# A change to a kernel

A Trainium2 kernel in raw Bass for eight cores. Each change is traced through the code before it is run; then its result is given, and at the end why.

## The inputs

From the reference program:

~~~python
D_MODEL = 1024
BATCH = 8
SEQ = 2048
DEPTH = 1
HEAD_DIM = 64
N_Q_HEADS = 8
N_KV_HEADS = 2
GROUP = N_Q_HEADS // N_KV_HEADS
WINDOW = 128
BLOCK = 128
ATTN_WIDTH = N_Q_HEADS * HEAD_DIM
KV_WIDTH = N_KV_HEADS * HEAD_DIM
CONV_CHANNELS = 512
CONV_GROUPS = 8
CONV_WIDTH = 31
N_BRANCHES = 2
Q_OFF = 0
K_OFF = Q_OFF + ATTN_WIDTH
V_OFF = K_OFF + KV_WIDTH
GLU_OFF = V_OFF + KV_WIDTH
GATE_OFF = GLU_OFF + 2 * CONV_CHANNELS
IN_WIDTH = GATE_OFF + N_BRANCHES * D_MODEL
D_FF = int(math.ceil(8 * D_MODEL / 3 / 256)) * 256
EPS = 1e-5
NEG = -1e30
kernel_name = "hybrid_swa_sink_conformer_conv_gated"
def setup_inputs(seed: int = 0) -> dict:
    key = jax.random.key(seed)
    ks = jax.random.split(key, 20)
    L, D, C = DEPTH, D_MODEL, CONV_CHANNELS
    nrm = lambda k, shape, fan_in: jax.random.normal(k, shape, jnp.float32) * fan_in ** -0.5
    gain = lambda k, shape: 1.0 + 0.01 * jax.random.normal(k, shape, jnp.float32)
    small = lambda k, shape: 0.01 * jax.random.normal(k, shape, jnp.float32)
    return {
        "x": jax.random.normal(ks[0], (BATCH, SEQ, D), jnp.float32),
        "g_mix_norm": gain(ks[1], (L, D)),
        "w_in": nrm(ks[2], (L, D, IN_WIDTH), D),
        "b_in": small(ks[3], (L, IN_WIDTH)),
        "sinks": 0.5 * jax.random.normal(ks[4], (L, N_Q_HEADS), jnp.float32),
        "conv_w": nrm(ks[5], (L, CONV_WIDTH, C), CONV_WIDTH),
        "conv_b": small(ks[6], (L, C)),
        "ln_g": gain(ks[7], (L, C)),
        "ln_b": small(ks[8], (L, C)),
        "w_attn_proj": nrm(ks[9], (L, ATTN_WIDTH, D), ATTN_WIDTH),
        "w_conv_proj": nrm(ks[10], (L, C, D), C),
        "b_conv_proj": small(ks[11], (L, D)),
        "w_out": nrm(ks[12], (L, D, D), D),
        "g_ffn_norm": gain(ks[13], (L, D)),
        "w_ffn_in": nrm(ks[14], (L, D, 2 * D_FF), D),
        "w_ffn_down": nrm(ks[15], (L, D_FF, D), D_FF),
        "g_final": gain(ks[16], (D,)),
    }
~~~

## The kernel

This version passes the check below. Parts that the changes do not touch are left out, as marked.

~~~python
from contextlib import ExitStack
import numpy as np
import concourse.bass as bass
import concourse.mybir as mybir
from concourse.bass_utils import run_bass_kernel_spmd
F32 = mybir.dt.float32
BF16 = mybir.dt.bfloat16
I32 = mybir.dt.int32
AF = mybir.ActivationFunctionType
ALU = mybir.AluOpType
NCORES = 8
D = 1024
T = 2048
NTT = 16
NTG = 4
HD = 64
NQH = 8
ATTN_W = 512
CC = 512
CW = 31
Q_OFF = 0
K_OFF = 512
V_OFF = 640
GLU_OFF = 768
GATE_OFF = 1792
IN_W = 3840
DFF = 2816
NFF = 22
EPS = 1e-5
SCALE = HD ** -0.5
FF_GROUPS = [5, 5, 6, 6]
NRING = 14
MORD = [(c, g) for c in range(3) for g in range(2)] + [(c, 2) for c in range(3)] + [(3, g) for g in range(3)] \
    + [(c, 3) for c in range(4)] + [(c, g) for c in range(4, 8) for g in range(4)]
FORD = [(f, g) for f in range(2) for g in range(3)] + [(f, 3) for f in range(2)] \
    + [(f, g) for f in range(2, NFF) for g in range(4)]
NORMS = {n: 8 + n for n in range(8)}
NMW = 24
NRW = NMW + 2 * NFF
class Arena:
    def __init__(self, t, nbytes):
        self.t = t
        self.nbytes = nbytes
        self.off = 0
    def region(self, nbytes):
        o = self.off
        self.off += (nbytes + 31) // 32 * 32
        assert self.off <= self.nbytes, self.off
        return o
    def f32(self, off, n):
        assert off % 4 == 0 and off + 4 * n <= self.nbytes, (off, n)
        return self.t[:, off // 4: off // 4 + n]
    def bf16(self, off, n):
        assert off % 4 == 0 and n % 2 == 0 and off + 2 * n <= self.nbytes, (off, n)
        return self.t[:, off // 4: off // 4 + n // 2].bitcast(BF16)
    def i32(self, off, n):
        return self.t[:, off // 4: off // 4 + n].bitcast(I32)
def build_program():
    nc = bass.Bass("TRN2", target_bir_lowering=False)
    stack = ExitStack()
    def din(name, shape):
        return nc.dram_tensor(name, list(shape), F32, kind="ExternalInput").ap()
# ... lines 63 to 79 left out
    out_d = nc.dram_tensor("out", [T, D], F32, kind="ExternalOutput").ap()
    z_d = nc.dram_tensor("z_scratch", [4, 128, 32 + T], BF16, kind="Internal").ap()
    ARENA_BYTES = 211968
    arena_t = stack.enter_context(nc.sbuf_tensor("arena", [128, ARENA_BYTES // 4], F32))
    A = Arena(arena_t, ARENA_BYTES)
    GBC = A.region(4096)
    IDENT = A.region(256)
    IDF = A.region(64 * 4)
    ONES = A.region(256)
    NROW = 50
    CST = A.region(64 * 4)
    BVBC = A.region(128 * 4)
    SINK = A.region(8 * 4)
    SSO = A.region(48 * 4)
    RSTDO = A.region(48 * 4)
    EPSB = A.region(32)
    EM = A.region(64)
    MH = A.region(32)
    WCOL = A.region(16 * 8 * 4)
    DEN = A.region(16 * 4)
    JUNK = A.region(32)
    HT = A.region(32768)
    AC = A.region(32768)
    WAB = A.region(28672)
    XR = A.region(16384)
    XN = A.region(8192)
    QKVZ = A.region(4096 + 4096 + 4160 + 4352)
    QT1 = A.region(4096)
    ZS = A.region(17408)
    WS = A.region(8192)
    PT = A.region(8192 + 3072)
    TN = A.region(4096)
    LNR = A.region(8192 + 4096 + 4096 + 4096 + 4096)
# ... lines 113 to 127 left out
    hT = A.bf16(HT, 8 * T).rearrange("p (c t) -> p c t", c=8)
    attnT = A.bf16(AC, 4 * T).rearrange("p (c t) -> p c t", c=4)
    convT = A.bf16(AC + 16384, 4 * T).rearrange("p (c t) -> p c t", c=4)
    wqkv = A.bf16(WAB, 8 * 768).rearrange("p (k m) -> p k m", k=8)
# ... lines 132 to 136 left out
    kT = A.bf16(QKVZ + 4096, T)
    v_aug = A.bf16(QKVZ + 8192, 16 * 2 * 65).rearrange("p (n g d) -> p n g d", n=16, g=2)
    ZPAD = 32
    zT = A.bf16(QKVZ + 12352, 2 * 512).rearrange("p (c t) -> p c t", c=2)
    zpad = A.bf16(QKVZ + 12352 + 2048, 4 * 32).rearrange("p (c t) -> p c t", c=4)
    ZSW = 544
    zs = [A.bf16(ZS + 4352 * i, 4 * ZSW).rearrange("p (g t) -> p g t", g=4) for i in range(4)]
    wS = A.bf16(WS, 16 * 8 * 32).rearrange("p (g m c) -> p g m c", g=16, m=8)
    ptb = A.bf16(PT, 2 * 2048).rearrange("p (s w g q) -> p s w g q", s=2, w=2, g=2)
# ... lines 146 to 163 left out
    def mT(c):
        return (mTa if c < 4 else mTb)[:, c % 4, :]
# ... lines 166 to 168 left out
    x2 = [A.f32(o, 1024) for o in x2_off]
    xn_f = A.bf16(HT, 1024)
    lo_f = A.f32(HT + 4096, 512)
    actT = A.bf16(XR, 6 * T).rearrange("p (f t) -> p f t", f=6)
    wd_sb = [A.bf16(o, 6 * 1024).rearrange("p (f n) -> p f n", f=6) for o in (ZS, LNR)]
    sgt = A.f32(LNR + 12288, 2 * 512).rearrange("p (b t) -> p b t", b=2)
    ps_t = stack.enter_context(nc.psum_tensor("ps", [128, 8 * 512], F32))
    ps = [ps_t[:, 512 * i:512 * (i + 1)] for i in range(8)]
# ... lines 177 to 179 left out
    R_CB, R_LG, R_LB, R_BCP = 30, 34, 38, 42
    B_K, B_GA, B_GB, B_G0, B_G1 = 4, 6, 10, 14, 22
    def col(i):
        return cst[:, i:i + 1]
    def sem(name):
        return stack.enter_context(nc.semaphore(name))
# ... lines 186 to 198 left out
    p_q, p_k, p_v, p_s, p_pv, p_aT = (sem("p_" + n) for n in ("q", "k", "v", "s", "pv", "aT"))
    p_gb, p_ga, p_c, p_lm, p_lq = (sem("p_" + n) for n in ("gb", "ga", "c", "lm", "lq"))
    p_g0, p_ya, p_g1, p_yc = (sem("p_" + n) for n in ("g0", "ya", "g1", "yc"))
    p_o, p_h2, p_fg, p_fu, p_fd = (sem("p_" + n) for n in ("o", "h2", "fg", "fu", "fd"))
    a_sq, a_rt, a_hT, a_sink, a_exp, a_aT = (sem("a_" + n) for n in ("sq", "rt", "hT", "sink", "exp", "aT"))
# ... lines 204 to 206 left out
    v_gbc, v_w32, v_em, v_cst, v_wc, v_ap, v_hT = (sem("v_" + n) for n in ("gbc", "w32", "em", "cst", "wc", "ap", "hT"))
    v_q, v_k, v_v, v_dn, v_pn, v_tn1, v_z = (sem("v_" + n) for n in ("q", "k", "v", "dn", "pn", "tn1", "z"))
    v_ybf, v_mn, v_stB, v_stA, v_aff, v_cv = (sem("v_" + n) for n in ("ybf", "mn", "stB", "stA", "aff", "cv"))
    v_e2, v_e3, v_m, v_o, v_ap2 = (sem("v_" + n) for n in ("e2", "e3", "m", "o", "ap2"))
    v_act, v_d, v_frc, v_flo = (sem("v_" + n) for n in ("act", "d", "frc", "flo"))
    g_c, g_w32z, g_vone, g_zpad, g_diag = (sem("g_" + n) for n in ("c", "w32z", "vone", "zpad", "diag"))
    g_rs, g_sel, g_ln, g_g1, g_rs2, g_fhi = (sem("g_" + n) for n in ("rs", "sel", "ln", "g1", "rs2", "fhi"))
    C_SS, C_EPS, C_MH, C_ONESF, C_IOTA, C_ID, C_IDF, C_ONES = range(1, 9)
    def si(n, w):
        return 0 if n == 0 else 2 * n - (1 if w == 1 else 0)
    midx = {u: i for i, u in enumerate(MORD)}
    fidx = {u: i for i, u in enumerate(FORD)}
    ring_at = []
    count = [0] * NRING
    for i in range(NRW):
        count[i % NRING] += 32 if i < NMW and i % 3 == 0 else 16
        ring_at.append(count[i % NRING])
    def f_first(gi):
        return sum(FF_GROUPS[:gi])
    bank_of = {}
    freed = [None] * 8
    turn = [0, 4, 4]
    block = stack.enter_context(nc.Block())
    @block.tensor
    def _(pe):
        def claim(b, sem_, value):
            if freed[b] is not None:
                pe.wait_ge(*freed[b])
            freed[b] = (sem_, value)
        def bank(name, sem_, value):
            b = turn[1] + turn[0] % turn[2]
            turn[0] += 1
            claim(b, sem_, value)
            bank_of[name] = b
            return ps[b]
        def h_wait(tg):
            pe.wait_ge(v_hT, 4 * tg + 4)
            pe.wait_ge(a_hT, 4 * tg + 4)
        def proj(out, lhs, tg):
            for k in range(8):
                ins = pe.matmul(out=out, lhsT=lhs(k), rhs=hT[:, k, tg * 512:(tg + 1) * 512], start=k == 0, stop=k == 7)
            return ins
        def q_mm(out, k, h, tg):
            for g in range(2):
                ins = pe.matmul(out=out[64 * g:64 * g + 64, :], lhsT=wqkv[:, k, 256 * g + 64 * h:256 * g + 64 * h + 64],
                                rhs=hT[:, k, tg * 512:(tg + 1) * 512], start=k == 0, stop=k == 7,
                                tile_position=(0, 64 * g))
            return ins
        def hT_tile(tt):
            pe.wait_ge(v_ap, tt + 1)
            for hh in range(2):
                if tt < 4:
                    claim(2 * tt + hh, v_hT if hh == 0 else a_hT, tt + 1)
                    bank_of["hT", tt, hh] = 2 * tt + hh
                else:
                    bank(("hT", tt, hh), v_hT if hh == 0 else a_hT, tt + 1)
                o = ps_bf[bank_of["hT", tt, hh]]
                for c in range(4):
                    ins = pe.transpose(out=o[:, c * 128:(c + 1) * 128],
                                       in_=xn[:, tt % 4, (4 * hh + c) * 128:(4 * hh + c + 1) * 128], identity=ident)
                ins.then_inc(p_hT, 1)
        def k_unit(tg):
            o = bank(("k", tg), v_k, tg + 1)
            proj(o, lambda k: wqkv[:, k, 512:640], tg).then_inc(p_k, 1)
        def v_unit(tg):
            o = bank(("v", tg), v_v, tg + 1)
            for j in range(4):
                tt = 4 * tg + j
                for k in range(8):
                    ins = pe.matmul(out=o[:, j * 128:(j + 1) * 128], lhsT=hT[:, k, tt * 128:(tt + 1) * 128],
                                    rhs=wqkv[:, k, 640:768], start=k == 0, stop=k == 7)
            ins.then_inc(p_v, 1)
        def q_unit(tg, h):
            o = bank(("q", tg, h), v_q, 4 * tg + h + 1)
            for k in range(8):
                ins = q_mm(o, k, h, tg)
            ins.then_inc(p_q, 1)
        def scores(n, w):
            tg, kb = n // 4, n - 1 + w
            i = si(n, w)
            if w == 1 and n % 4 == 0:
                pe.wait_ge(v_q, 4 * tg + 4)
                pe.wait_ge(v_k, tg + 1)
            claim(0, a_exp, i + 1)
            claim(1, a_exp, i + 1)
            for g in range(2):
                rows = slice(64 * g, 64 * g + 64)
                ins = pe.matmul(out=ps[g], lhsT=kT[rows, kb * 128:(kb + 1) * 128],
                                rhs=qT[tg % 2][rows, :, (n % 4) * 128:(n % 4 + 1) * 128], start=True, stop=True)
            ins.then_inc(p_s, 1)
        def pv(n):
            s = n % 2
            pe.wait_ge(g_sel, si(n, 0) + 1)
            if n % 4 == 0:
                pe.wait_ge(g_vone, 1)
                pe.wait_ge(v_v, n // 4 + 1)
            claim(2, v_pn, n + 1)
            claim(3, v_pn, n + 1)
            for g in range(2):
                for i in range(4):
                    o = ps[2 + g][:, i * 65:(i + 1) * 65]
                    if n > 0:
                        pe.matmul(out=o, lhsT=ptb[:, s, 0, g, i * 128:(i + 1) * 128], rhs=v_aug[:, n - 1, g, :],
                                  start=True, stop=False)
                    ins = pe.matmul(out=o, lhsT=ptb[:, s, 1, g, i * 128:(i + 1) * 128], rhs=v_aug[:, n, g, :],
                                    start=n == 0, stop=True)
            ins.then_inc(p_pv, 1)
        def aT_block(n):
            pe.wait_ge(v_pn, n + 1)
            bank(("aT", n), a_aT, n + 1)
            o = ps_bf[bank_of["aT", n]]
            for c in range(4):
                ins = pe.transpose(out=o[:, c * 128:(c + 1) * 128], in_=attn_tm[:, n % 3, c * 128:(c + 1) * 128],
                                   identity=ident)
            ins.then_inc(p_aT, 1)
        def glu_b(t, u):
            o = bank(("gb", t, u), a_tanh, 4 * t + u + 1)
            for k in range(8):
                if t == 0 and u == 0 and k % 2 == 0:
                    pe.wait_ge(d_glu[k // 2], 32)
                ins = pe.matmul(out=o, lhsT=wglu[:, k, 512 + 128 * u:640 + 128 * u], rhs=hT[:, k, t * 512:(t + 1) * 512],
                                start=k == 0, stop=k == 7)
            ins.then_inc(p_gb, 1)
        def glu_a(t, u):
            o = bank(("ga", t, u), v_z, 4 * t + u + 1)
            proj(o, lambda k: wglu[:, k, 128 * u:128 * u + 128], t).then_inc(p_ga, 1)
        def conv(t, c):
            pe.wait_ge(d_fill[c], 64 * (t + 1))
            pe.wait_ge(g_diag, 4 * c + 4)
            o = bank(("c", t, c), a_csq, 4 * t + c + 1)
            for m in range(8):
                for cg in range(4):
                    ins = pe.matmul(out=o[32 * cg:32 * (cg + 1), :], lhsT=wS[:, 4 * c + cg, m, :],
                                    rhs=zs[c][:, cg, 4 * m:4 * m + 512], start=m == 0, stop=m == 7,
                                    tile_position=(0, 32 * cg))
            ins.then_inc(p_c, 1)
        def ln_sums(t):
            pe.wait_ge(g_c, C_ONES)
            pe.wait_ge(v_ybf, 4 * t + 4)
            o = bank(("lm", t), v_mn, 2 * t + 1)
            for c in range(4):
                ins = pe.matmul(out=o, lhsT=ones_bf, rhs=ybf[:, c, :], start=c == 0, stop=c == 3)
            ins.then_inc(p_lm, 1)
            pe.wait_ge(a_csq, 4 * t + 4)
            o = bank(("lq", t), v_stB, t + 1)
            for c in range(4):
                ins = pe.matmul(out=o, lhsT=ones_bf, rhs=ysq[:, c, :], start=c == 0, stop=c == 3)
            ins.then_inc(p_lq, 1)
        pe.wait_ge(g_c, C_ONESF)
        pe.wait_ge(d_grow, 16)
        for hh in range(2):
            claim(hh, v_gbc, hh + 1)
            pe.matmul(out=ps[hh], lhsT=onesf, rhs=grow[:, 512 * hh:512 * (hh + 1)], start=True, stop=True).then_inc(p_gbc, 1)
        pe.wait_ge(g_c, C_ID)
        for tt in range(4):
            hT_tile(tt)
        pe.wait_ge(g_c, C_IDF)
        pe.wait_ge(d_brow, 16 * 7)
        claim(3, v_cst, 1)
        pe.transpose(out=ps[3][:, 0:NROW], in_=brow, identity=identf[0:NROW, 0:NROW]).then_inc(p_cst, 1)
        h_wait(0)
        for h in range(4):
            claim(h, v_q, 4)
            bank_of["q", 0, h] = h
        o_k = bank(("k", 0), v_k, 1)
        for k in range(8):
            pe.wait_ge(d_qkv[k], 16)
            for h in range(4):
                ins = q_mm(ps[h], k, h, 0)
                if k == 7:
                    ins.then_inc(p_q, 1)
            ins = pe.matmul(out=o_k, lhsT=wqkv[:, k, 512:640], rhs=hT[:, k, 0:512], start=k == 0, stop=k == 7)
        ins.then_inc(p_k, 1)
        v_unit(0)
        pe.wait_ge(v_w32, 1)
        claim(2, v_wc, 1)
        selv = ident[0:32, 0:32].rearrange("p (m q) -> p m q", q=4)
        for G in range(16):
            for jj in range(4):
                ins = pe.matmul(out=ps[2][32 * jj:32 * (jj + 1), 8 * G:8 * (G + 1)],
                                lhsT=w32b[:, 32 * G:32 * (G + 1)], rhs=selv[:, :, jj],
                                start=True, stop=True, tile_position=(0, 32 * jj))
        ins.then_inc(p_wc, 1)
        scores(0, 1)
        hT_tile(4)
        hT_tile(5)
        scores(1, 1)
        hT_tile(6)
        hT_tile(7)
        pv(0)
        scores(1, 0)
        h_wait(1)
        k_unit(1)
        q_unit(1, 0)
        aT_block(0)
        q_unit(1, 1)
        scores(2, 1)
        pv(1)
        q_unit(1, 2)
        scores(2, 0)
        q_unit(1, 3)
        aT_block(1)
        v_unit(1)
        scores(3, 1)
        for t in range(NTG):
            for u in range(4):
                n = 4 * t + u
                if t >= 1:
                    scores(n, 1)
                if 1 <= t < 3 and u == 3:
                    q_unit(t + 1, 2)
                if u == 0:
                    h_wait(t)
                glu_b(t, u)
                if n == 0:
                    pv(2)
                    scores(3, 0)
                if t >= 1:
                    pv(n - 1)
                    scores(n, 0)
                if 1 <= t < 3 and u == 3:
                    q_unit(t + 1, 3)
                glu_a(t, u)
                if n - 1 in NORMS:
                    hT_tile(NORMS[n - 1])
                if t >= 1:
                    if u == 0 and t >= 2:
                        ln_sums(t - 2)
                    if u == 1 and t < 3:
                        h_wait(t + 1)
                        k_unit(t + 1)
                        q_unit(t + 1, 0)
                        q_unit(t + 1, 1)
                    if u == 2 and t < 3:
                        v_unit(t + 1)
# ... lines 442 to 483 left out
        def h2_tile(tt):
            pe.wait_ge(v_ap2, tt + 1)
            bank(("h2", tt), a_h2, tt + 1)
            o = ps_bf[bank_of["h2", tt]]
            for c in range(8):
                ins = pe.transpose(out=o[:, c * 128:(c + 1) * 128], in_=xn[:, tt % 4, c * 128:(c + 1) * 128],
                                   identity=ident)
            ins.then_inc(p_h2, 1)
        for tt in range(NTT):
            if tt % 4 == 0:
                pe.wait_ge(v_m, midx[7, tt // 4] + 1)
            for fh in range(2):
                if tt == 0:
                    pe.wait_ge(d_wo[fh], 16)
                o = bank(("o", tt, fh), v_o, 2 * tt + fh + 1)
                for k in range(8):
# ... lines 500 to 504 left out
        for gi, nf in enumerate(FF_GROUPS):
            f0 = f_first(gi)
            for j in range(4 * f0, 4 * (f0 + nf)):
# ... lines 508 to 515 left out
                if tg == 0:
                    pe.wait_ge(d_ring[rg], ring_at[ig])
                o = bank(("fg", j), a_si, j + 1)
                proj(o, lambda k: ring[rg][:, k, :], tg).then_inc(p_fg, 1)
                if tg == 0:
                    pe.wait_ge(d_ring[ru], ring_at[iu])
                o = bank(("fu", j), v_act, j + 1)
                proj(o, lambda k: ring[ru][:, k, :], tg).then_inc(p_fu, 1)
            pe.wait_ge(d_wd[gi % 2], 16 * (gi // 2 + 1))
            for tt in range(NTT):
                if tt % 4 == 0:
                    pe.wait_ge(v_act, fidx[f0 + nf - 1, tt // 4] + 1)
                for fh in range(2):
                    j = 32 * gi + 2 * tt + fh
                    o = bank(("d", j), v_d, j + 1)
                    for fi in range(nf):
                        ins = pe.matmul(out=o, lhsT=actT[:, fi, tt * 128:(tt + 1) * 128],
                                        rhs=wd_sb[gi % 2][:, fi, fh * 512:(fh + 1) * 512], start=fi == 0, stop=fi == nf - 1)
                    ins.then_inc(p_fd, 1)
    @block.scalar
    def _(act):
        def square(tt):
            j = tt % 4
            act.wait_ge(d_x[j], 16 * (tt // 4 + 1))
            if tt >= 4:
                act.wait_ge(p_hT, 2 * (tt - 4) + 2)
            act.activation(out=xn[:, j, :], in_=xst[:, j, :], func=AF.Square, scale=1.0 / 32.0,
                           accum_out=ss[:, tt:tt + 1]).then_inc(a_sq, 1)
        def square_root(tt):
            square(tt)
            act.wait_ge(a_sq, tt + 1)
            act.activation(out=rstd[:, tt:tt + 1], in_=ss[:, tt:tt + 1], func=AF.Ln, bias=epsb).then_inc(a_rt, 1)
            act.wait_ge(a_rt, 2 * tt + 1)
            act.activation(out=rstd[:, tt:tt + 1], in_=rstd[:, tt:tt + 1], func=AF.Exp, scale=-0.5).then_inc(a_rt, 1)
        def hT_copy(tt):
            act.wait_ge(p_hT, 2 * tt + 2)
            act.activation(out=hT[:, 4:8, tt * 128:(tt + 1) * 128],
                           in_=ps_bf[bank_of["hT", tt, 1]][:, 0:512].rearrange("p (c j) -> p c j", c=4),
                           func=AF.Copy).then_inc(a_hT, 1)
        def aT_copy(n):
            act.wait_ge(p_aT, n + 1)
            act.activation(out=attnT[:, :, n * 128:(n + 1) * 128],
                           in_=ps_bf[bank_of["aT", n]][:, 0:512].rearrange("p (c j) -> p c j", c=4),
                           func=AF.Copy).then_inc(a_aT, 1)
        def exp(n, w):
            i = si(n, w)
            act.wait_ge(p_s, i + 1)
            if n >= 2:
                act.wait_ge(p_pv, n - 1)
            act.activation(out=ptb[:, n % 2, w, :, :].rearrange("p g q -> p (g q)"), in_=ps_t[:, 0:1024], func=AF.Exp,
                           scale=SCALE).then_inc(a_exp, 1)
        def glu_tanh(t, u):
            i = 4 * t + u
            act.wait_ge(p_gb, i + 1)
            if i >= 2:
                act.wait_ge(v_z, i - 1)
            act.activation(out=tnh[:, u % 2, :], in_=ps[bank_of["gb", t, u]], func=AF.Tanh, scale=0.5,
                           bias=col(B_GB + u)).then_inc(a_tanh, 1)
        def conv_out(t, c):
            i = 4 * t + c
            act.wait_ge(p_c, i + 1)
            if t >= 2:
                act.wait_ge(v_cv, i - 7)
            if t == 1 and c == 0:
                act.wait_ge(p_hT, 32)
            act.activation(out=y32[t % 2][:, c, :], in_=ps[bank_of["c", t, c]], func=AF.Identity,
                           bias=col(R_CB + c)).then_inc(a_cid, 1)
            if t >= 1:
                act.wait_ge(p_lq, t)
            act.activation(out=ysq[:, c, :], in_=ps[bank_of["c", t, c]], func=AF.Square,
                           bias=col(R_CB + c)).then_inc(a_csq, 1)
        def ln_root(t):
            act.wait_ge(v_stB, t + 1)
            act.activation(out=stB, in_=stB, func=AF.Ln).then_inc(a_ln, 1)
            act.wait_ge(a_ln, t + 1)
            act.activation(out=stB, in_=stB, func=AF.Exp, scale=-0.5).then_inc(a_rs, 1)
        def ln_tanh(t, c):
            i = 4 * t + c
            act.wait_ge(v_aff, i + 1)
            if i >= 2:
                act.wait_ge(v_cv, i - 1)
            act.activation(out=th[:, c % 2, :], in_=y32[t % 2][:, c, :], func=AF.Tanh).then_inc(a_th, 1)
        act.dma_start(out=grow, in_=g_mix_d).then_inc(d_grow, 16)
        act.dma_start(out=w32[1:32, :], in_=conv_w_d).then_inc(d_cw, 16)
        act.wait_ge(g_c, C_EPS)
        act.activation(out=junk, in_=epsb, func=AF.Ln)
        for tt in range(4):
            square_root(tt)
        for tt in range(4):
            hT_copy(tt)
        act.wait_ge(d_sink, 16)
        act.activation(out=expsink, in_=expsink, func=AF.Exp).then_inc(a_sink, 1)
        act.wait_ge(v_cst, 3)
        square_root(4)
        square_root(5)
        for h in (2, 3):
            act.wait_ge(p_q, h + 1)
            act.activation(out=qT[0][:, h, :], in_=ps[bank_of["q", 0, h]], func=AF.Identity, bias=col(h)).then_inc(v_q, 1)
        square_root(6)
        exp(0, 1)
        hT_copy(4)
        square_root(7)
        hT_copy(5)
        exp(1, 1)
        hT_copy(6)
        hT_copy(7)
        exp(1, 0)
        aT_copy(0)
        exp(2, 1)
        exp(2, 0)
        aT_copy(1)
        exp(3, 1)
        for t in range(NTG):
            for u in range(4):
# ... lines 630 to 632 left out
                if n == 1 or n >= 5:
                    aT_copy(2 if n == 1 else n - 2)
                if t >= 1 and u == 3:
                    conv_out(t - 1, 1)
# ... lines 637 to 643 left out
                if t == 0:
                    square(NORMS[n])
                if n - 1 in NORMS:
                    hT_copy(NORMS[n - 1])
                if t == 1:
                    square(NORMS[n])
                if t >= 1:
                    if t >= 3 and u == 0:
                        ln_tanh(t - 3, 0)
                        ln_tanh(t - 3, 1)
                    if t >= 2 and u == 1:
                        ln_root(t - 2)
                    if u >= 2:
                        conv_out(t - 1, 2 * u - 4)
                    if t >= 3 and u >= 2:
                        ln_tanh(t - 3, u)
        def gates(i):
            c, tg = MORD[i]
            eb = i % 2
            act.wait_ge(p_g0, i + 1)
            if i == 1:
                act.wait_ge(p_pv, 16)
            if i >= 2:
                act.wait_ge(v_e2, i - 1)
            act.activation(out=etmp[:, eb, 0, :], in_=ps[bank_of["g0", i]], func=AF.Tanh, scale=0.5,
                           bias=col(B_G0 + c)).then_inc(a_g0, 1)
            act.wait_ge(p_g1, i + 1)
            if i >= 2:
                act.wait_ge(v_e3, i - 1)
            act.activation(out=etmp[:, eb, 1, :], in_=ps[bank_of["g1", i]], func=AF.Tanh, scale=0.5,
                           bias=col(B_G1 + c)).then_inc(a_g1, 1)
        aT_copy(14)
# ... lines 676 to 694 left out
        def h2_copy(tt):
            act.wait_ge(p_h2, tt + 1)
            act.activation(out=hT[:, :, tt * 128:(tt + 1) * 128],
                           in_=ps_bf[bank_of["h2", tt]].rearrange("p (c j) -> p c j", c=8),
                           func=AF.Copy).then_inc(a_h2, 1)
        for tt in range(NTT):
            act.wait_ge(v_o, 2 * tt + 2)
            if tt >= 4:
                act.wait_ge(p_h2, tt - 3)
            act.activation(out=xn[:, tt % 4, :], in_=x2[tt], func=AF.Square, scale=1.0 / 32.0,
                           accum_out=ss[:, 16 + tt:17 + tt]).then_inc(a_sq2, 1)
            if tt >= 2:
                h2_copy(tt - 2)
        for j in range(4 * NFF):
            act.wait_ge(p_fg, j + 1)
            if j >= 2:
                act.wait_ge(v_act, j - 1)
            if j == 0:
                act.wait_ge(p_o, 32)
            act.activation(out=sgt[:, j % 2, :], in_=ps[bank_of["fg", j]], func=AF.Silu).then_inc(a_si, 1)
            if j == 3:
                h2_copy(14)
                h2_copy(15)
        act.wait_ge(p_fu, 4 * NFF)
        for tt in range(NTT):
            c = 32 + tt
            act.wait_ge(v_d, 96 + 2 * tt + 2)
            if tt >= 1:
                act.wait_ge(a_fsq, tt)
            act.activation(out=xn_f, in_=x2[tt], func=AF.Square, scale=1.0 / 32.0,
                           accum_out=ss[:, c:c + 1]).then_inc(a_fsq, 1)
            act.wait_ge(a_fsq, tt + 1)
            act.activation(out=rstd[:, c:c + 1], in_=ss[:, c:c + 1], func=AF.Sqrt, bias=epsb).then_inc(a_frt, 1)
            if tt < 14:
                act.wait_ge(v_frc, tt + 1)
                act.activation(out=x2[tt][:, 512:1024], in_=x2[tt][:, 512:1024], func=AF.Copy,
                               scale=rstd[:, c:c + 1]).then_inc(a_fhi, 1)
        act.wait_ge(v_frc, 16)
        act.wait_ge(g_fhi, 15)
        act.activation(out=lo_f, in_=lo_f, func=AF.Copy, scale=rstd[:, 47:48]).then_inc(a_fhi, 1)
        act.wait_ge(a_fhi, 15)
        act.dma_start(out=ov[:, 15, 0:512], in_=lo_f).then_inc(d_out, 16)
    @block.vector
    def _(dve):
        def apply(tt):
            if tt < 8:
                dve.wait_ge(a_rt, 2 * tt + 2)
            else:
                dve.wait_ge(g_rs, 2 * tt - 14)
            dve.scalar_tensor_tensor(out=xn[:, tt % 4, :], in0=xst[:, tt % 4, :], scalar=rstd[:, tt:tt + 1], in1=gbc,
                                     op0=ALU.mult, op1=ALU.mult).then_inc(v_ap, 1)
        def hT_copy(tt):
            dve.wait_ge(p_hT, 2 * tt + 1)
            dve.tensor_copy(out=hT[:, 0:4, tt * 128:(tt + 1) * 128],
                            in_=ps_bf[bank_of["hT", tt, 0]][:, 0:512].rearrange("p (c j) -> p c j", c=4)).then_inc(v_hT, 1)
        def q_out(tg, h):
            dve.wait_ge(p_q, 4 * tg + h + 1)
            if tg >= 2 and h == 0:
                dve.wait_ge(p_s, si(4 * (tg - 2) + 3, 0) + 1)
            dve.tensor_scalar(out=qT[tg % 2][:, h, :], in0=ps[bank_of["q", tg, h]], scalar1=col(h), scalar2=None,
                              op0=ALU.add).then_inc(v_q, 1)
        def k_out(tg):
            dve.wait_ge(p_k, tg + 1)
            dve.tensor_scalar(out=kT[:, tg * 512:(tg + 1) * 512], in0=ps[bank_of["k", tg]], scalar1=col(B_K), scalar2=None,
                              op0=ALU.add).then_inc(v_k, 1)
        def v_out(tg):
            dve.wait_ge(p_v, tg + 1)
            dve.tensor_tensor(out=v_aug[:, 4 * tg:4 * tg + 4, :, 0:64],
                              in0=ps[bank_of["v", tg]].rearrange("p (n g d) -> p n g d", n=4, g=2),
                              in1=bv_bc.rearrange("p (g d) -> p g d", g=2).unsqueeze(1).broadcast_to([128, 4, 2, 64]),
                              op=ALU.add).then_inc(v_v, 1)
        def pv_out(n):
            b = n % 2
            pso = ps_t[:, 1024:2048].rearrange("p (g f) -> p g f", g=2)[:, :, 0:260] \
                .rearrange("p g (h d) -> p g h d", h=4)
            dn = den[:, b, :].rearrange("p (g h) -> p g h", g=2)
            dve.wait_ge(p_pv, n + 1)
            dve.tensor_tensor(out=dn, in0=pso[:, :, :, 64], in1=expsink.rearrange("p (g h) -> p g h", g=2),
                              op=ALU.add).then_inc(v_dn, 1)
            dve.wait_ge(v_dn, 2 * n + 1)
            dve.reciprocal(out=den[:, b, :], in_=den[:, b, :]).then_inc(v_dn, 1)
            dve.wait_ge(v_dn, 2 * n + 2)
            if n >= 3:
                dve.wait_ge(p_aT, n - 2)
            dve.tensor_tensor(out=attn_tm[:, n % 3, :].rearrange("p (g h d) -> p g h d", g=2, h=4), in0=pso[:, :, :, 0:64],
                              in1=dn.unsqueeze(3).broadcast_to([128, 2, 4, 64]), op=ALU.mult).then_inc(v_pn, 1)
        def glu_t1(t, u):
            dve.wait_ge(a_tanh, 4 * t + u + 1)
            dve.tensor_scalar(out=tnh[:, u % 2, :], in0=tnh[:, u % 2, :], scalar1=1.0, scalar2=None,
                              op0=ALU.add).then_inc(v_tn1, 1)
        def glu_z(t, u):
            i = 4 * t + u
            dve.wait_ge(p_ga, i + 1)
            dve.wait_ge(v_tn1, i + 1)
            if i >= 2:
                dve.wait_ge(d_zst, 16 * (i - 1))
            dve.scalar_tensor_tensor(out=zT[:, u % 2, :], in0=ps[bank_of["ga", t, u]], scalar=col(B_GA + u),
                                     in1=tnh[:, u % 2, :], op0=ALU.add, op1=ALU.mult).then_inc(v_z, 1)
        def ybf_out(t, c):
            dve.wait_ge(a_cid, 4 * t + c + 1)
            if t >= 1:
                dve.wait_ge(p_lm, t)
            dve.tensor_copy(out=ybf[:, c, :], in_=y32[t % 2][:, c, :]).then_inc(v_ybf, 1)
        def ln_var(t):
            dve.wait_ge(p_lm, t + 1)
            dve.tensor_copy(out=stM, in_=ps[bank_of["lm", t]]).then_inc(v_mn, 1)
            if t >= 1:
                dve.wait_ge(g_ln, 8 * t)
            dve.wait_ge(v_mn, 2 * t + 1)
            dve.tensor_tensor(out=stA, in0=stM, in1=stM, op=ALU.mult).then_inc(v_mn, 1)
            dve.wait_ge(p_lq, t + 1)
            dve.wait_ge(v_mn, 2 * t + 2)
            dve.scalar_tensor_tensor(out=stB, in0=ps[bank_of["lq", t]], scalar=EPS, in1=stA, op0=ALU.add,
                                     op1=ALU.subtract).then_inc(v_stB, 1)
        def ln_mean(t):
            dve.wait_ge(a_rs, t + 1)
            dve.tensor_tensor(out=stA, in0=stM, in1=stB, op=ALU.mult).then_inc(v_stA, 1)
        def ln_affine(t, c):
            dve.wait_ge(g_ln, 8 * t + 2 * c + 2)
            dve.tensor_scalar(out=y32[t % 2][:, c, :], in0=y32[t % 2][:, c, :], scalar1=col(R_LG + c), scalar2=col(R_LB + c),
                              op0=ALU.mult, op1=ALU.add).then_inc(v_aff, 1)
        def ln_silu(t, c):
            dve.wait_ge(a_th, 4 * t + c + 1)
            dve.scalar_tensor_tensor(out=convT[:, c, t * 512:(t + 1) * 512], in0=th[:, c % 2, :], scalar=1.0,
                                     in1=y32[t % 2][:, c, :], op0=ALU.add, op1=ALU.mult).then_inc(v_cv, 1)
        for hh in range(2):
            dve.wait_ge(p_gbc, hh + 1)
            dve.tensor_copy(out=gbc[:, 512 * hh:512 * (hh + 1)], in_=ps[hh]).then_inc(v_gbc, 1)
        dve.wait_ge(g_c, C_ID)
        dve.tensor_tensor(out=emask, in0=ident[:, 0:32], in1=ident[:, 32:64], op=ALU.add).then_inc(v_em, 1)
        dve.wait_ge(v_em, 1)
        dve.tensor_tensor(out=emask, in0=emask, in1=ident[:, 64:96], op=ALU.add).then_inc(v_em, 1)
        dve.wait_ge(v_em, 2)
        dve.tensor_tensor(out=emask, in0=emask, in1=ident[:, 96:128], op=ALU.add).then_inc(v_em, 1)
        dve.wait_ge(v_gbc, 2)
        apply(0)
# ... lines 831 to 872 left out
        for t in range(NTG):
            for u in range(4):
# ... lines 875 to 893 left out
                    hT_copy(NORMS[n - 1])
                if t >= 1:
                    if t >= 2 and u == 0:
                        ln_var(t - 2)
                    if u == 1 and t < 3:
                        k_out(t + 1)
                        q_out(t + 1, 0)
                        q_out(t + 1, 1)
                    if t >= 2 and u == 1:
                        ln_mean(t - 2)
                    if u == 2 and t < 3:
                        v_out(t + 1)
                    if t >= 2 and u == 3:
                        ln_affine(t - 2, 0)
                        ln_affine(t - 2, 1)
                    if t >= 3 and u == 0:
                        ln_affine(t - 3, 2)
                        ln_affine(t - 3, 3)
                    if t >= 3 and u == 1:
                        ln_silu(t - 3, 0)
                        ln_silu(t - 3, 1)
                    if t >= 3 and u >= 2:
                        ln_silu(t - 3, u)
                if n in NORMS:
                    apply(NORMS[n])
        def merge_a(i):
            eb = i % 2
            dve.wait_ge(p_ya, i + 1)
            dve.wait_ge(a_g0, i + 1)
            if i == 1:
                dve.wait_ge(d_zst, 256)
            if i >= 2:
                dve.wait_ge(v_m, i - 1)
            dve.scalar_tensor_tensor(out=etmp[:, eb, 2, :], in0=etmp[:, eb, 0, :], scalar=1.0, in1=ps[bank_of["ya", i]],
                                     op0=ALU.add, op1=ALU.mult).then_inc(v_e2, 1)
        def merge_c(i):
            c, tg = MORD[i]
# ... lines 931 to 935 left out
            dve.scalar_tensor_tensor(out=etmp[:, eb, 3, :], in0=ps[bank_of["yc", i]], scalar=col(R_BCP + c),
                                     in1=etmp[:, eb, 1, :], op0=ALU.add, op1=ALU.mult).then_inc(v_e3, 1)
            dve.wait_ge(v_e3, i + 1)
            if c == 4 and tg == 0:
                dve.wait_ge(v_cv, 16)
                dve.wait_ge(p_lq, 4)
            dve.tensor_tensor(out=mT(c)[:, tg * 512:(tg + 1) * 512], in0=etmp[:, eb, 2, :], in1=etmp[:, eb, 3, :],
                              op=ALU.add).then_inc(v_m, 1)
        ybf_out(2, 2)
        ybf_out(2, 3)
# ... lines 946 to 975 left out
        def apply2(tt):
            dve.wait_ge(g_rs2, 2 * tt + 2)
            if tt == 0:
                dve.wait_ge(d_gbc, 16)
            dve.scalar_tensor_tensor(out=xn[:, tt % 4, :], in0=x2[tt], scalar=rstd[:, 16 + tt:17 + tt], in1=gbc,
                                     op0=ALU.mult, op1=ALU.mult).then_inc(v_ap2, 1)
        for tt in range(NTT):
            dve.wait_ge(d_x2[tt], 16)
            for fh in range(2):
                xs_ = x2[tt][:, fh * 512:(fh + 1) * 512]
                dve.wait_ge(p_o, 2 * tt + fh + 1)
                dve.scalar_tensor_tensor(out=xs_, in0=ps[bank_of["o", tt, fh]], scalar=0.5, in1=xs_, op0=ALU.mult,
                                         op1=ALU.add).then_inc(v_o, 1)
            if tt >= 1:
                apply2(tt - 1)
        apply2(15)
        for gi, nf in enumerate(FF_GROUPS):
            f0 = f_first(gi)
            for j in range(4 * f0, 4 * (f0 + nf)):
                f, tg = FORD[j]
                dve.wait_ge(a_si, j + 1)
                dve.wait_ge(p_fu, j + 1)
                if gi == 0 and f == 4 and tg == 0:
                    dve.wait_ge(p_h2, 16)
                if gi >= 1 and f == f0 and tg == 0:
                    dve.wait_ge(p_fd, 32 * gi)
                dve.tensor_tensor(out=actT[:, f - f0, tg * 512:(tg + 1) * 512], in0=sgt[:, j % 2, :],
                                  in1=ps[bank_of["fu", j]], op=ALU.mult).then_inc(v_act, 1)
            for tt in range(NTT):
                for fh in range(2):
                    j = 32 * gi + 2 * tt + fh
                    xs_ = x2[tt][:, fh * 512:(fh + 1) * 512]
                    dve.wait_ge(p_fd, j + 1)
                    if gi == 0:
                        dve.wait_ge(v_ap2, tt + 1)
                    else:
                        dve.wait_ge(v_d, j - 31)
                    dve.tensor_tensor(out=xs_, in0=xs_, in1=ps[bank_of["d", j]], op=ALU.add).then_inc(v_d, 1)
                if gi == 3:
                    for f_tt in ([tt - 1] if 1 <= tt < 15 else [14, 15] if tt == 15 else []):
                        c = 32 + f_tt
                        dve.wait_ge(a_frt, f_tt + 1)
                        dve.reciprocal(out=rstd[:, c:c + 1], in_=rstd[:, c:c + 1]).then_inc(v_frc, 1)
                        dve.wait_ge(v_frc, f_tt + 1)
                        if f_tt == 0:
                            dve.wait_ge(d_gbc, 32)
                        for h in {14: (0, 1), 15: (1,)}.get(f_tt, (0,)):
                            part = x2[f_tt][:, 512 * h:512 * h + 512]
                            dve.scalar_tensor_tensor(out=part, in0=part, scalar=rstd[:, c:c + 1],
                                                     in1=gbc[:, 512 * h:512 * h + 512], op0=ALU.mult,
                                                     op1=ALU.mult).then_inc(v_flo, 1)
    @block.gpsimd
    def _(pool):
        def rms_root(tt):
            pool.wait_ge(a_sq, tt + 1)
            pool.tensor_scalar(out=rstd[:, tt:tt + 1], in0=ss[:, tt:tt + 1], scalar1=EPS, scalar2=None,
                               op0=ALU.add).then_inc(g_rs, 1)
            pool.wait_ge(g_rs, 2 * tt - 15)
            pool.tensor_tensor(out=rstd[:, tt:tt + 1], in0=rstd[:, tt:tt + 1], in1=mhalf[:, 0:1],
                               op=ALU.pow).then_inc(g_rs, 1)
        def select(n, w):
            i = si(n, w)
            pool.wait_ge(a_exp, i + 1)
            sl = ptb[:, n % 2, w, :, :].rearrange("p g (h q) -> p g h q", h=4)
            if w == 1:
                pool.affine_select(out=sl, in_=sl, pattern=[[0, 2], [0, 4], [1, 128]], base=0, channel_multiplier=-1,
                                   compare_op=ALU.is_ge, fill=0.0).then_inc(g_sel, 1)
            else:
                pool.affine_select(out=sl, in_=sl, pattern=[[0, 2], [0, 4], [-1, 128]], base=-1, channel_multiplier=1,
                                   compare_op=ALU.is_ge, fill=0.0).then_inc(g_sel, 1)
        def ln_norm(t, c):
            if c == 0:
                pool.wait_ge(v_stA, t + 1)
            pool.tensor_tensor(out=y32[t % 2][:, c, :], in0=y32[t % 2][:, c, :], in1=stB, op=ALU.mult).then_inc(g_ln, 1)
            pool.wait_ge(g_ln, 8 * t + 2 * c + 1)
            pool.tensor_tensor(out=y32[t % 2][:, c, :], in0=y32[t % 2][:, c, :], in1=stA, op=ALU.subtract).then_inc(g_ln, 1)
# ... lines 1052 to 1082 left out
        def qkv_load(k):
            pool.dma_start(out=wqkv[:, k, :], in_=w_in_d[128 * k:128 * (k + 1), 0:768]).then_inc(d_qkv[k], 16)
        pool.memset(ones_bf, 1.0 / CC).then_inc(g_c, 1)
        pool.memset(v_aug[:, :, :, 64:65], 1.0).then_inc(g_vone, 1)
# ... lines 1087 to 1127 left out
        for i in range(32):
            c, tg = MORD[i]
            pool.wait_ge(a_g1, i + 1)
            pool.tensor_scalar(out=etmp[:, i % 2, 1, :], in0=etmp[:, i % 2, 1, :], scalar1=1.0, scalar2=1.0,
                               op0=ALU.add, op1=ALU.mult).then_inc(g_g1, 1)
            if i == 4:
                pool.wait_ge(p_c, 16)
# ... lines 1135 to 1150 left out
        for tt in range(NTT):
            c = 16 + tt
            pool.wait_ge(a_sq2, tt + 1)
            pool.tensor_scalar(out=rstd[:, c:c + 1], in0=ss[:, c:c + 1], scalar1=EPS, scalar2=None,
                               op0=ALU.add).then_inc(g_rs2, 1)
            pool.wait_ge(g_rs2, 2 * tt + 1)
            pool.tensor_tensor(out=rstd[:, c:c + 1], in0=rstd[:, c:c + 1], in1=mhalf[:, 0:1],
                               op=ALU.pow).then_inc(g_rs2, 1)
        def wd_load(gi):
            f0, nf = f_first(gi), FF_GROUPS[gi]
            if gi < 2:
                pool.wait_ge(p_o, 32)
            else:
                pool.wait_ge(p_fd, 32 * (gi - 1))
            pool.dma_start(out=wd_sb[gi % 2][:, 0:nf, :],
                           in_=w_fd_d[f0 * 128:(f0 + nf) * 128, :].rearrange("(f p) n -> p f n", p=128)).then_inc(d_wd[gi % 2], 16)
        wd_load(0)
        for f in range(NFF):
# ... lines 1169 to 1173 left out
        for tt in range(14):
# ... lines 1175 to 1178 left out
            pool.tensor_tensor(out=hi, in0=hi, in1=gbc[:, 512:1024], op=ALU.mult).then_inc(g_fhi, 1)
        pool.wait_ge(v_d, 127)
        pool.tensor_tensor(out=lo_f, in0=x2[15][:, 0:512], in1=gbc[:, 0:512], op=ALU.mult).then_inc(g_fhi, 1)
    @block.sync
    def _(sp):
        def x_load(tt):
            j = tt % 4
            if tt >= 4:
                sp.wait_ge(v_ap, tt - 3)
            sp.dma_start(out=xst[:, j, :], in_=xv[:, tt, :]).then_inc(d_x[j], 16)
        for tt in range(4):
# ... lines 1190 to 1204 left out
        for tt in range(5, 8):
            x_load(tt)
        sp.wait_ge(d_glu[2], 32)
        for tt in range(8, 12):
# ... lines 1209 to 1230 left out
        for tt in range(5):
            sp.dma_start(out=x2[tt], in_=xv[:, tt, :]).then_inc(d_x2[tt], 16)
        sp.wait_ge(v_cv, 16)
        for tt in range(5, 7):
            sp.dma_start(out=x2[tt], in_=xv[:, tt, :]).then_inc(d_x2[tt], 16)
        sp.wait_ge(p_yc, 32)
        for tt in range(7, 15):
            sp.dma_start(out=x2[tt], in_=xv[:, tt, :]).then_inc(d_x2[tt], 16)
        sp.wait_ge(v_m, 32)
        sp.dma_start(out=x2[15], in_=xv[:, 15, :]).then_inc(d_x2[15], 16)
        sp.wait_ge(v_ap2, 16)
        sp.dma_start(out=gbc, in_=g_fin_d.broadcast_to([128, D])).then_inc(d_gbc, 16)
        for tt in range(14):
            sp.wait_ge(v_flo, tt + 1)
            sp.wait_ge(g_fhi, tt + 1)
            sp.dma_start(out=ov[:, tt, :], in_=x2[tt]).then_inc(d_out, 16)
        sp.wait_ge(v_flo, 16)
        sp.dma_start(out=ov[:, 14, :], in_=x2[14]).then_inc(d_out, 16)
        sp.wait_ge(v_flo, 17)
        sp.dma_start(out=ov[:, 15, 512:1024], in_=x2[15][:, 512:1024]).then_inc(d_out, 16)
        sp.wait_ge(d_out, 16 * 17)
    stack.close()
    return nc
_NC_CACHE = {}
def _get_nc():
    if "nc" not in _NC_CACHE:
        _NC_CACHE["nc"] = build_program()
    return _NC_CACHE["nc"]
# ... lines 1259 to 1285 left out
def kernel(**inputs):
    inputs = {k: np.asarray(v) for k, v in inputs.items()}
    nc = _get_nc()
    in_maps = make_in_maps(inputs)
    res = run_bass_kernel_spmd(nc, in_maps, core_ids=list(range(NCORES)))
    out = np.stack([np.asarray(r["out"]).reshape(T, D) for r in res.results], axis=0)
    return out.astype(np.float32)
~~~

## The check

Each version is built for the chip and then run in the instruction-level simulator with its race detector on. The run must end, and the outputs must be finite and agree with the reference within bounds. A version can fail by a data race, a semaphore race, a deadlock, NaN or inf, wrong values, a read of memory that it has not written, or a refusal by the build. The simulator fills memory that was never written with NaN and refuses most reads of bytes that still belong to an earlier tile. The race detector takes semaphore waits and drains, with what follows from them, as order. Queue order serves between TensorE's matmuls and transposes, except in the row-tile case below; on another engine it does not order a compute instruction's write after an earlier compute instruction's read, whatever the distance. It also counts as data races, when nothing orders them, two engines on one PSUM bank and 32-partition quadrant, reads included; two matmuls from different row tiles of one tiling mode into one bank and quadrant; and two Pool instructions in which different Q7 cores both read or both write the same 16 partitions, the cores being counted from each operand's start partition. A wait on an engine's compute instruction covers its earlier compute instructions. Most reads of SBUF or PSUM bytes last written under another tensor's name are refused, padding included.

## Change 1, to the kernel above

~~~diff
--- before.py
+++ after.py
@@ -223,6 +223,8 @@
         ring_at.append(count[i % NRING])
     def f_first(gi):
         return sum(FF_GROUPS[:gi])
+    def parts(j):
+        return ((0, 256), (256, 256)) if j == 127 else ((0, 512),)
     bank_of = {}
     freed = [None] * 8
     turn = [0, 4, 4]
@@ -287,11 +289,12 @@
             if w == 1 and n % 4 == 0:
                 pe.wait_ge(v_q, 4 * tg + 4)
                 pe.wait_ge(v_k, tg + 1)
-            claim(0, a_exp, i + 1)
-            claim(1, a_exp, i + 1)
+            b = 0 if w == 1 else 2
+            claim(b, a_exp, i + 1)
+            claim(b + 1, a_exp, i + 1)
             for g in range(2):
                 rows = slice(64 * g, 64 * g + 64)
-                ins = pe.matmul(out=ps[g], lhsT=kT[rows, kb * 128:(kb + 1) * 128],
+                ins = pe.matmul(out=ps[b + g], lhsT=kT[rows, kb * 128:(kb + 1) * 128],
                                 rhs=qT[tg % 2][rows, :, (n % 4) * 128:(n % 4 + 1) * 128], start=True, stop=True)
             ins.then_inc(p_s, 1)
         def pv(n):
@@ -300,11 +303,11 @@
             if n % 4 == 0:
                 pe.wait_ge(g_vone, 1)
                 pe.wait_ge(v_v, n // 4 + 1)
-            claim(2, v_pn, n + 1)
-            claim(3, v_pn, n + 1)
+            claim(0, v_pn, n + 1)
+            claim(1, v_pn, n + 1)
             for g in range(2):
                 for i in range(4):
-                    o = ps[2 + g][:, i * 65:(i + 1) * 65]
+                    o = ps[g][:, i * 65:(i + 1) * 65]
                     if n > 0:
                         pe.matmul(out=o, lhsT=ptb[:, s, 0, g, i * 128:(i + 1) * 128], rhs=v_aug[:, n - 1, g, :],
                                   start=True, stop=False)
@@ -368,15 +371,13 @@
         for h in range(4):
             claim(h, v_q, 4)
             bank_of["q", 0, h] = h
-        o_k = bank(("k", 0), v_k, 1)
         for k in range(8):
             pe.wait_ge(d_qkv[k], 16)
             for h in range(4):
                 ins = q_mm(ps[h], k, h, 0)
                 if k == 7:
                     ins.then_inc(p_q, 1)
-            ins = pe.matmul(out=o_k, lhsT=wqkv[:, k, 512:640], rhs=hT[:, k, 0:512], start=k == 0, stop=k == 7)
-        ins.then_inc(p_k, 1)
+        k_unit(0)
         v_unit(0)
         pe.wait_ge(v_w32, 1)
         claim(2, v_wc, 1)
@@ -393,26 +394,28 @@
         scores(1, 1)
         hT_tile(6)
         hT_tile(7)
+        scores(1, 0)
         pv(0)
-        scores(1, 0)
         h_wait(1)
         k_unit(1)
         q_unit(1, 0)
         aT_block(0)
         q_unit(1, 1)
         scores(2, 1)
+        scores(2, 0)
+        q_unit(1, 2)
         pv(1)
-        q_unit(1, 2)
-        scores(2, 0)
         q_unit(1, 3)
         aT_block(1)
         v_unit(1)
         scores(3, 1)
+        scores(3, 0)
         for t in range(NTG):
             for u in range(4):
                 n = 4 * t + u
                 if t >= 1:
                     scores(n, 1)
+                    scores(n, 0)
                 if 1 <= t < 3 and u == 3:
                     q_unit(t + 1, 2)
                 if u == 0:
@@ -420,10 +423,8 @@
                 glu_b(t, u)
                 if n == 0:
                     pv(2)
-                    scores(3, 0)
                 if t >= 1:
                     pv(n - 1)
-                    scores(n, 0)
                 if 1 <= t < 3 and u == 3:
                     q_unit(t + 1, 3)
                 glu_a(t, u)
@@ -528,10 +529,12 @@
                 for fh in range(2):
                     j = 32 * gi + 2 * tt + fh
                     o = bank(("d", j), v_d, j + 1)
-                    for fi in range(nf):
-                        ins = pe.matmul(out=o, lhsT=actT[:, fi, tt * 128:(tt + 1) * 128],
-                                        rhs=wd_sb[gi % 2][:, fi, fh * 512:(fh + 1) * 512], start=fi == 0, stop=fi == nf - 1)
-                    ins.then_inc(p_fd, 1)
+                    for lo, w in parts(j):
+                        for fi in range(nf):
+                            ins = pe.matmul(out=o[:, lo:lo + w], lhsT=actT[:, fi, tt * 128:(tt + 1) * 128],
+                                            rhs=wd_sb[gi % 2][:, fi, fh * 512 + lo:fh * 512 + lo + w],
+                                            start=fi == 0, stop=fi == nf - 1)
+                        ins.then_inc(p_fd, 1)
     @block.scalar
     def _(act):
         def square(tt):
@@ -562,7 +565,7 @@
             act.wait_ge(p_s, i + 1)
             if n >= 2:
                 act.wait_ge(p_pv, n - 1)
-            act.activation(out=ptb[:, n % 2, w, :, :].rearrange("p g q -> p (g q)"), in_=ps_t[:, 0:1024], func=AF.Exp,
+            act.activation(out=ptb[:, n % 2, w, :, :].rearrange("p g q -> p (g q)"), in_=ps_t[:, 0:1024] if w == 1 else ps_t[:, 1024:2048], func=AF.Exp,
                            scale=SCALE).then_inc(a_exp, 1)
         def glu_tanh(t, u):
             i = 4 * t + u
@@ -613,8 +616,8 @@
             act.activation(out=qT[0][:, h, :], in_=ps[bank_of["q", 0, h]], func=AF.Identity, bias=col(h)).then_inc(v_q, 1)
         square_root(6)
         exp(0, 1)
+        square_root(7)
         hT_copy(4)
-        square_root(7)
         hT_copy(5)
         exp(1, 1)
         hT_copy(6)
@@ -653,10 +656,10 @@
                         ln_tanh(t - 3, 1)
                     if t >= 2 and u == 1:
                         ln_root(t - 2)
+                    if t >= 3 and u >= 2:
+                        ln_tanh(t - 3, u)
                     if u >= 2:
                         conv_out(t - 1, 2 * u - 4)
-                    if t >= 3 and u >= 2:
-                        ln_tanh(t - 3, u)
         def gates(i):
             c, tg = MORD[i]
             eb = i % 2
@@ -718,7 +721,7 @@
         act.wait_ge(p_fu, 4 * NFF)
         for tt in range(NTT):
             c = 32 + tt
-            act.wait_ge(v_d, 96 + 2 * tt + 2)
+            act.wait_ge(v_d, 96 + 2 * tt + 2 + (tt == 15))
             if tt >= 1:
                 act.wait_ge(a_fsq, tt)
             act.activation(out=xn_f, in_=x2[tt], func=AF.Square, scale=1.0 / 32.0,
@@ -765,7 +768,7 @@
                               op=ALU.add).then_inc(v_v, 1)
         def pv_out(n):
             b = n % 2
-            pso = ps_t[:, 1024:2048].rearrange("p (g f) -> p g f", g=2)[:, :, 0:260] \
+            pso = ps_t[:, 0:1024].rearrange("p (g f) -> p g f", g=2)[:, :, 0:260] \
                 .rearrange("p g (h d) -> p g h d", h=4)
             dn = den[:, b, :].rearrange("p (g h) -> p g h", g=2)
             dve.wait_ge(p_pv, n + 1)
@@ -903,6 +906,8 @@
                         ln_mean(t - 2)
                     if u == 2 and t < 3:
                         v_out(t + 1)
+                    if t >= 3 and u >= 2:
+                        ln_silu(t - 3, u)
                     if t >= 2 and u == 3:
                         ln_affine(t - 2, 0)
                         ln_affine(t - 2, 1)
@@ -912,8 +917,6 @@
                     if t >= 3 and u == 1:
                         ln_silu(t - 3, 0)
                         ln_silu(t - 3, 1)
-                    if t >= 3 and u >= 2:
-                        ln_silu(t - 3, u)
                 if n in NORMS:
                     apply(NORMS[n])
         def merge_a(i):
@@ -1004,13 +1007,15 @@
             for tt in range(NTT):
                 for fh in range(2):
                     j = 32 * gi + 2 * tt + fh
-                    xs_ = x2[tt][:, fh * 512:(fh + 1) * 512]
-                    dve.wait_ge(p_fd, j + 1)
                     if gi == 0:
                         dve.wait_ge(v_ap2, tt + 1)
                     else:
                         dve.wait_ge(v_d, j - 31)
-                    dve.tensor_tensor(out=xs_, in0=xs_, in1=ps[bank_of["d", j]], op=ALU.add).then_inc(v_d, 1)
+                    for part, (lo, w) in enumerate(parts(j)):
+                        xs_ = x2[tt][:, fh * 512 + lo:fh * 512 + lo + w]
+                        dve.wait_ge(p_fd, j + part + 1)
+                        dve.tensor_tensor(out=xs_, in0=xs_, in1=ps[bank_of["d", j]][:, lo:lo + w],
+                                          op=ALU.add).then_inc(v_d, 1)
                 if gi == 3:
                     for f_tt in ([tt - 1] if 1 <= tt < 15 else [14, 15] if tt == 15 else []):
                         c = 32 + f_tt
~~~

### Trace

1. The hunks, in order:
- `parts(j)`: a new helper that gives two 256-column pieces for j = 127 and one 512-column piece otherwise.
- `scores`: w = 1 stays on banks 0 and 1; w = 0 goes to banks 2 and 3.
- `pv`: moves from banks 2 and 3 to banks 0 and 1.
- Start-up: the interleaved k projection of group 0 becomes `k_unit(0)` after the q loop.
- PE order: `scores(n, 0)` moves ahead of `pv(n - 1)`, in the prologue and in the loop.
- FFN down matmul on PE: loops over `parts(j)`, with one `p_fd` increment per piece.
- `exp` on ACT: the source is PSUM columns 0:1024 for w = 1 and 1024:2048 for w = 0.
- ACT: `square_root(7)` goes before `hT_copy(4)`, and `ln_tanh(t - 3, u)` before `conv_out`.
- ACT final loop: the `v_d` wait is one higher at tt = 15.
- `pv_out` on DVE: reads columns 0:1024.
- DVE: `ln_silu(t - 3, u)` moves ahead of `ln_affine(t - 2, …)`.
- DVE final add: loops over `parts(j)`, waiting on `p_fd` at `j + part + 1`.

2. Do the score banks agree between writer and reader? PE writes `ps[b + g]`: banks 0 and 1 are columns 0:1024, banks 2 and 3 are 1024:2048. `exp` selects the same halves by w. `pv` writes `ps[g]`, and `pv_out` reads `ps_t[:, 0:1024]` as two 512-wide groups cut to 260. All agree.

3. Are the reused banks protected, and can the waits circle? First trips:
- `scores(0, 1)` claims banks 0 and 1, free at a_exp 1. `scores(1, 1)` waits for that and leaves a_exp 2.
- `scores(1, 0)` claims bank 2 (v_wc 1) and bank 3 (v_q 4), leaving a_exp 3.
- `pv(0)` waits g_sel 1 and a_exp 2, that is `exp(1, 1)`. On ACT this follows `hT_copy(4)` and `hT_copy(5)`, whose PE transposes were issued earlier. `pv(0)` leaves v_pn 1.
- `scores(2, 1)` waits v_pn 1, which `aT_block(0)` in front of it already waits for.
- `scores(2, 0)` waits a_exp 3. `pv(1)` waits a_exp 4, and `exp(2, 1)` needs p_s 4 and p_pv 1, both issued earlier on PE.
- `scores(3, 1)` waits v_pn 2, also awaited by `aT_block(1)`. `scores(3, 0)` waits a_exp 5. `pv(2)` waits a_exp 6, from `exp(3, 1)`, which needs p_pv 2.
No cycle up to here.

4. A middle trip, n = 6: `scores(6, 1)` waits v_pn 5, from `pv(4)`, issued in trip 5. `scores(6, 0)` waits a_exp 11, from `exp(5, 0)`, which needs p_pv 4 and so only `pv(3)`. `pv(5)` then waits a_exp 12, from `exp(6, 1)`, which needs p_pv 5 and so `pv(4)`. This needs ACT to issue `exp(6, 1)` ahead of anything that depends on `pv(5)`. Lines 630 to 632 are left out; they stand before `aT_copy(n - 2)`, and `aT_copy(4)` needs only v_pn 5 anyway. The last trip, n = 15, has the same shape. No printed line makes a cycle.

5. Does `ptb` keep its old data until used? `exp(n, ·)` waits p_pv ≥ n - 1, which means `pv(n - 2)`, the last reader of slot n % 2, has completed. Moving the scores earlier leaves that wait in place.

6. Row tiles: the two score matmuls of a window use partitions 0–63 and 64–127 and write different banks. When another matmul takes one of those banks, `claim` puts an ACT or DVE wait between them, and that reader waited for the earlier matmuls. No two row tiles meet in one bank unordered.

7. `k_unit(0)`: it still calls `bank(("k", 0), v_k, 1)` before `v_unit(0)`, so the rotation keeps its order. All `d_qkv[k]` waits precede it on PE, and it increments p_k once. `square_root(7)` needs p_hT 8, from `hT_tile(3)`, and its x load; neither depends on `hT_copy(4)`.

8. Convolution reorder at t = 3. `ln_tanh(0, 2)` waits v_aff 3, from `ln_affine(0, 2)` at u = 0, and v_cv 1, from `ln_silu(0, 0)` at u = 1. `ln_silu(0, 2)` waits a_th 3, then gives v_cv 3. `conv_out(2, 0)` needs v_cv 1. At u = 3, `conv_out(2, 1)` needs v_cv 2 and `conv_out(2, 2)` needs v_cv 3. `ln_silu(0, 3)` follows with a_th 4. The counts keep their order, so `y32[0]` is not overwritten before it is read.

9. The tail counts. At j = 127, PE raises p_fd to 128 after piece 0 and 129 after piece 1. DVE raises v_d to 128 and 129. ACT at tt = 15 waits 96 + 30 + 2 + 1 = 129, so the square sees both pieces. Pool's `pool.wait_ge(v_d, 127)` covers j = 126, which holds `x2[15][:, 0:512]`. The waits `p_fd, 32 * gi` go no higher than 96. No count is off.

10. Can DVE touch the bank while PE still writes it? For j = 127, `o = bank(("d", j), v_d, j + 1)` is called once, so both pieces are in one 2 KiB bank, on all 128 partitions. PE issues six matmuls into `o[:, 0:256]`, the last with `ins.then_inc(p_fd, 1)`, and goes straight on to six into `o[:, 256:512]`. No wait stands between the pieces. DVE issues `dve.wait_ge(p_fd, j + part + 1)`, which is 128 for part 0, and then reads `ps[bank_of["d", j]][:, 0:256]`. That wait orders the read only after piece 0.

11. Does disjointness of columns help? The Trainium skill's PSUM page says that a TensorE write and a VectorE access to one bank and quadrant collide even at disjoint columns, and advises guarding by bank and quadrant rather than by address. Piece 1 writes the same four quadrants of the same bank. Its completion is p_fd 129, which DVE awaits only after issuing the part 0 add. In the other direction, PE waits on no v_d from that add. Hence the part 0 read and the piece 1 writes are unordered.

12. Could another wait order them? DVE's other wait here is `v_d` at j - 31 = 96, long met. The claim ran before piece 0. Nothing else closes the pair.

13. Weighing: the score and attention rework holds on the printed lines, with a small remaining doubt over the left-out ACT and DVE lines. The split of the last down projection leaves a TensorE write and a VectorE read on one bank with no order, on every schedule. The new operands are in-range slices, so no refusal by the build shows. The forecast is a data race at j = 127, a PSUM bank conflict.

Verdict before the run: it fails with a data race (chance of passing: 4 in 100).

### Result

The version failed with a data race.

~~~text
PsumBankConflict: PSUM bank conflict (core 0): DVE READ(ps) and the earlier PE WRITE(ps) both use PSUM bank 3, partitions 0-31, and nothing orders them: the earlier instruction is PE instruction #5055 and engine DVE is only synchronized with PE instructions through #5049.
Prior Instruction I-6190 :  PE Matmult out=[dt.float32@ps_set+1792:[[4096, 128], [1, 256]]] in=[dt.bfloat16@arena_set+99552:[[105984, 128], [1, 256]], dt.bfloat16@arena_set+62656:[[105984, 128], [1, 128]]] start_tensor_calc=False stop_tensor_calc=True tile_size=(128, 128) tile_position=(0, 0)  update:S[p_fd]++1
Current Instruction I-8878 : DVE TensorTensor out=[dt.float32@arena_set+31904:[[52992, 128], [1, 256]]] in=[dt.float32@arena_set+31904:[[52992, 128], [1, 256]], dt.float32@ps_set+1536:[[4096, 128], [1, 256]]] op=AluOpType.add  update:S[v_d]++1
~~~

## Trying a fix

Steps 10 and 11 found this. PE #5055, at `ps_set+1792`, ends piece 1 of j = 127; DVE I-8878 adds piece 0 from `ps_set+1536`, both bank 3. DVE's order stops at #5049, which piece 0's `p_fd` 128 explains. The pieces need separate banks.

~~~diff
--- before.py
+++ after.py
@@ -529,6 +529,6 @@
                 for fh in range(2):
                     j = 32 * gi + 2 * tt + fh
-                    o = bank(("d", j), v_d, j + 1)
-                    for lo, w in parts(j):
+                    for part, (lo, w) in enumerate(parts(j)):
+                        o = bank(("d", j + part), v_d, j + part + 1)
                         for fi in range(nf):
                             ins = pe.matmul(out=o[:, lo:lo + w], lhsT=actT[:, fi, tt * 128:(tt + 1) * 128],
@@ -1015,5 +1015,5 @@
                         xs_ = x2[tt][:, fh * 512 + lo:fh * 512 + lo + w]
                         dve.wait_ge(p_fd, j + part + 1)
-                        dve.tensor_tensor(out=xs_, in0=xs_, in1=ps[bank_of["d", j]][:, lo:lo + w],
+                        dve.tensor_tensor(out=xs_, in0=xs_, in1=ps[bank_of["d", j + part]][:, lo:lo + w],
                                           op=ALU.add).then_inc(v_d, 1)
                 if gi == 3:
~~~

Piece 1 takes the next bank of the rotation, so the add of piece 0 no longer shares a bank with it. Its claim waits for that bank's older reader, never for piece 0's add. `p_fd` and `v_d` still end at 129, and the name 128 is new. No further bank is claimed after it. The remaining risk is a fault in the attention rework or a left-out line that the first message hid; both seem small. Chance of passing: 93 in 100.

The patched version passed the check.

The pass confirms that separate banks end the conflict and that no second fault shows in the simulator; the patched version was not run on a chip. It cures the fault and keeps the split and its early add. The forecast's "next bank of the rotation" rests on left-out lines: as printed, `turn = [0, 4, 4]` never gives the bank reported, so they likely change it. No other printed place splits a result inside one bank, as change 1 did.

## Why change 1 failed

The rule that two engines on one bank and quadrant must be ordered stands in the check's text; the PSUM page adds that disjoint columns do not help. Before the change, one `p_fd` increment came after every write to the bank. That page's measurements raise `PSUM_COLLISION`, so on a chip the part 0 read could return wrong data and the run end with that error when the two overlap; this kernel was not run there.

The trace in hindsight. The forecast of the run was right, and steps 10 and 11 decided it. Step 12 rightly shut out other waits, since `v_d` at 127 - 31 = 96 concerns the previous group.

Step 4 rested partly on left-out lines, both the ACT lines it names and the `aT_block` calls of the main loop, which are not printed; step 8 also crosses unprinted ACT and DVE lines.

The patched version keeps the score, `pv` and convolution reorderings, so the doubt left in step 13 about them is settled for the simulator only.

To carry over. When one PSUM result is split into pieces with a semaphore increment each, so that another engine can read the first early, check whether the pieces share a bank and quadrant. If they do, the early wait must cover every piece's writes there, or the later pieces' writes must wait for the early read. Otherwise place the pieces so that they share no bank and quadrant, as the separate banks do here.
